# A change to a kernel

A Trainium2 kernel in Tile. Each change is traced through the code before it is run; then its result is given, and at the end why.

## The inputs

From the reference program:

~~~python
D_MODEL = 1024
BATCH = 1
SEQ = 512
DEPTH = 1
DEC_BATCH = 8
DEC_SEQ = 4
PAST_LEN = 2048
PAGE_SIZE = 128
D_ATT = D_MODEL // 2
D_SSM = D_MODEL - D_ATT
HEAD_DIM = 64
N_HEADS = D_ATT // HEAD_DIM
SSM_GROUP = 16
N_SSM_GROUPS = D_SSM // SSM_GROUP
SSM_STATE = 64
BRANCHES = ((128, 1), (512, 4), (2048, 16))
W_MAX = max(w for w, _ in BRANCHES)
N_BUCKETS = 32
MAX_DISTANCE = W_MAX
D_FF = ((8 * D_MODEL // 3 + 127) // 128) * 128
D_PLE = 256
D_IN = 3 * D_ATT + D_SSM
BLOCK_Q = 128
EPS = 1e-6
NEG = -1e30
kernel_name = 'hybrid_dilated_attn_s5_decoder_step'
_drawn_inputs = setup_inputs
def setup_inputs(seed: int = 0) -> dict:
    key = jax.random.key(seed)
    ks = iter(jax.random.split(key, 40))
    f32 = jnp.float32
    def nrm(shape, scale):
        return scale * jax.random.normal(next(ks), shape, f32)
    def gain(shape):
        return 1.0 + 0.05 * jax.random.normal(next(ks), shape, f32)
    cache_len = min(W_MAX, PAST_LEN)
    G, N, I = N_SSM_GROUPS, SSM_STATE, SSM_GROUP
    return {
        'x_prompt': nrm((BATCH, SEQ, D_MODEL), 1.0),
        'x_sample': nrm((DEC_BATCH, DEC_SEQ, D_MODEL), 1.0),
        'p_prompt': nrm((DEPTH, BATCH, SEQ, D_PLE), 1.0),
        'p_sample': nrm((DEPTH, DEC_BATCH, DEC_SEQ, D_PLE), 1.0),
        'cache_k': nrm((DEPTH, DEC_BATCH, cache_len, N_HEADS, HEAD_DIM), 1.0),
        'cache_v': nrm((DEPTH, DEC_BATCH, cache_len, N_HEADS, HEAD_DIM), 1.0),
        'state_ssm_re': nrm((DEPTH, DEC_BATCH, G, N), 0.1),
        'state_ssm_im': nrm((DEPTH, DEC_BATCH, G, N), 0.1),
        'rel_bias': nrm((N_BUCKETS, N_HEADS), 0.5),
        'w_in': nrm((DEPTH, D_MODEL, D_IN), D_MODEL ** -0.5),
        'w_out': nrm((DEPTH, D_MODEL, D_MODEL), D_MODEL ** -0.5),
        'norm_mix': gain((DEPTH, D_MODEL)),
        'norm_att_out': gain((DEPTH, D_ATT)),
        'norm_ssm_out': gain((DEPTH, D_SSM)),
        'norm_ffn': gain((DEPTH, 2, D_MODEL)),
        'ffn_w_gate': nrm((DEPTH, 2, D_MODEL, D_FF), D_MODEL ** -0.5),
        'ffn_w_up': nrm((DEPTH, 2, D_MODEL, D_FF), D_MODEL ** -0.5),
        'ffn_w_down': nrm((DEPTH, 2, D_FF, D_MODEL), D_FF ** -0.5),
        'ssm_a_re': -0.5 * jnp.exp(nrm((DEPTH, G, N), 0.02)),
        'ssm_a_im': jnp.pi * jnp.arange(N, dtype=f32)[None, None, :] + nrm((DEPTH, G, N), 0.02),
        'ssm_log_dt': jax.random.uniform(next(ks), (DEPTH, G), f32, math.log(1e-3), math.log(1e-1)),
        'ssm_b_re': nrm((DEPTH, G, N, I), (2 * I) ** -0.5),
        'ssm_b_im': nrm((DEPTH, G, N, I), (2 * I) ** -0.5),
        'ssm_c_re': nrm((DEPTH, G, I, N), (2 * N) ** -0.5),
        'ssm_c_im': nrm((DEPTH, G, I, N), (2 * N) ** -0.5),
        'ssm_d': nrm((DEPTH, D_SSM), 1.0),
        'w_glu': nrm((DEPTH, D_SSM, D_SSM), D_SSM ** -0.5),
        'b_glu': nrm((DEPTH, D_SSM), 0.01),
        'norm_ple': gain((DEPTH, D_MODEL)),
        'w_ple_gate': nrm((DEPTH, D_MODEL, D_MODEL), D_MODEL ** -0.5),
        'w_ple_proj': nrm((DEPTH, D_PLE, D_MODEL), D_PLE ** -0.5),
        'norm_final': gain((D_MODEL,)),
    }
def setup_inputs(seed=0):
    import zlib
    import numpy as np
    out = dict(_drawn_inputs(seed))
    spreads = {}
    factors = {'ssm_a_re': 17.137, 'b_glu': 24.797, 'norm_ple': 8.0}
    for name, (base, spread) in spreads.items():
        noise = np.random.default_rng([zlib.crc32(name.encode()), seed]).standard_normal(out[name].shape)
        drawn = base * np.exp(spread * noise) if base else spread * noise
        out[name] = __import__('jax').numpy.asarray(drawn.astype(out[name].dtype))
    for name, factor in factors.items():
        out[name] = (out[name] * factor).astype(out[name].dtype)
    return out
~~~

## The kernel

This version passes the check below. Parts that the changes do not touch are left out, as marked.

~~~python
import math
from contextlib import ExitStack
import numpy as np
import concourse.bass as bass
import concourse.tile as tile
from concourse import mybir
from concourse.masks import make_identity
from concourse._compat import with_exitstack
F32 = mybir.dt.float32
F32R = mybir.dt.float32r
I32 = mybir.dt.int32
AF = mybir.ActivationFunctionType
ALU = mybir.AluOpType
AX = mybir.AxisListType
P = 128
D = 1024
KB = D // P
S = 512
DB, DS = 8, 4
NS = DB * DS
NT = S + NS
HT = NT // 2
FF = 2816
FB = FF // P
DA = 512
HB = DA // P
NH, HD = 8, 64
G, N, I = 32, 64, 16
T = 8
NC = S // T
CC = NC + 2 * DB
CY = NC + DB
PAST = 2048
EPS = 1e-6
NEG = -1e30
BRANCHES = ((128, 1), (512, 4), (2048, 16))
NBUCK = 32
NFAR = 96
# ... lines 39 to 46 stand in the diff
    large = np.minimum(exact + (ratio * (NBUCK - exact)).astype(np.int64), NBUCK - 1)
    return np.where(dist < exact, dist, large)
def _shape_constants():
    oh = np.zeros((NBUCK + 1, OHC), np.float32)
    def put(cols, dist, branches):
        dist = np.asarray(dist, np.int64)
        cnt = np.zeros(dist.shape, np.int64)
        for b in branches:
            w, d = BRANCHES[b]
            cnt += (dist >= 0) & (dist <= w) & (dist % d == 0)
# ... lines 57 to 67 left out
    for t in range(DS):
        put(OHB + t * P + p, P + t - p, (0,))
        bt = np.arange(NS)
# ... lines 71 to 80 left out
def decoder_step(ctx: ExitStack, tc: tile.TileContext, a: dict, o: list):
    nc = tc.nc
    V, A, PE, SP, Q = nc.vector, nc.scalar, nc.tensor, nc.sync, nc.gpsimd
    def dram(t, off, dims):
        return bass.AP(tensor=t.tensor, offset=t.offset + off, ap=dims)
    base = ctx.enter_context(tc.tile_pool(name="base", bufs=1))
    wpool = ctx.enter_context(tc.tile_pool(name="wpool", bufs=1))
    small = ctx.enter_context(tc.tile_pool(name="small", bufs=2))
    dpool = ctx.enter_context(tc.tile_pool(name="dpool", bufs=1, space=bass.MemoryType.DRAM))
    def sb(pool, shape, name, dt=F32, **kw):
        return pool.tile(shape, dt, name=name, **kw)
    qD = dpool.tile([NS, DA], F32, name="qD")
    btD = dpool.tile([NH, P, 641], F32, name="btD")
    rvD = dpool.tile([NH, 640], F32, name="rvD")
    pD = dpool.tile([8, P, 512], F32, name="pD")
    coD = dpool.tile([8, P, 576], F32, name="coD")
    mD = dpool.tile([P, G, P], F32, name="mD")
    tabD = dpool.tile([4, P, 512], F32, name="tabD")
    ident = sb(base, [P, P], "ident")
# ... lines 100 to 106 left out
    gains = sb(base, [P, 6, KB], "gains")
    x = sb(base, [P, KB, NT], "x")
    xh = [sb(base, [P, HB, NT], f"xh{i}", F32R) for i in range(2)]
    xl = [sb(base, [P, HB, NT], f"xl{i}", F32R) for i in range(2)]
# ... lines 111 to 113 left out
    bglu = sb(base, [P, HB], "bglu")
    dsk = sb(base, [P, HB], "dsk")
    bfar = sb(base, [P, NH], "bfar")
    bnear = sb(base, [P, NH], "bnear")
    bb1 = sb(base, [P, DS, NH], "bb1")
    bnew = sb(base, [NS, DB, DS, NH], "bnew")
    h0 = sb(base, [P, 2, DB, 16], "h0")
    hA = sb(base, [P, 2, DB, 16], "hA")
    r8 = sb(base, [P, 16], "r8")
    hfin = sb(base, [P, 2, 16], "hfin")
    hs = sb(base, [P, 2, DB, 16], "hs")
    wlist, wsplit = [], []
    def wplan(src, nk):
        wlist.append((src, nk))
# ... lines 128 to 134 stand in the diff
            lo = wpool.tile([P, 8, P], F32R, name="wlo", bufs=WB)
            V.tensor_tensor(lo[:, :nk, :], raw[:, :nk, :], hi[:, :nk, :].bitcast(F32), ALU.subtract)
            wsplit.append((hi, lo))
    wused = [0]
    def wtile():
        while len(wsplit) < WB - 1:
            n = len(wsplit)
            wemit()
            if len(wsplit) == n:
                break
        w = wsplit.pop(0)
        wused[0] += 1
        return w
    def wsrc(w, ncol, k0, nk, c0):
        return dram(w, k0 * P * ncol + c0, [[ncol, P], [P * ncol, nk], [1, P]])
    def mm3(ps, w, k, zh, zl, first, last):
        hi, lo = w
        for n, (wt, z) in enumerate(((hi, zh), (hi, zl), (lo, zh))):
            for h in range(2):
                PE.matmul(ps[:, h, :HT], wt[:, k, :], z[:, h * HT:(h + 1) * HT],
                          start=first and n == 0, stop=last and n == 2)
    def xk(k):
        return xh[k // HB][:, k % HB, :], xl[k // HB][:, k % HB, :]
    def v2(ap):
        return ap.rearrange("p (h n) -> p h n", h=2)
# ... lines 160 to 174 left out
    class Stat:
        def __init__(self, n):
            self.n = n
            self.acc = sb(small, [P, NT], "sacc", bufs=2)
            self.k = 0
        def add(self, src):
            if self.k == 0:
                A.activation(self.acc, src, AF.Square)
            else:
                sq = tmp()
                A.activation(sq, src, AF.Square)
                V.tensor_add(self.acc, self.acc, sq)
            self.k += 1
        def finish(self):
            pt = psm()
            for i in range(4):
                PE.matmul(pt[:, i:i + 1], self.acc[:, i * P:(i + 1) * P], ones[:, 0:1], start=True, stop=True)
            PE.matmul(pt[:NS, 4:5], self.acc[:, S:], ones[:, 0:1], start=True, stop=True)
            ms = sb(small, [P, 4, 5], "ms")
            V.memset(ms[:, 0, 4:5], 1.0)
            V.tensor_scalar(ms[:, 0, 0:4], pt[:, 0:4], 1.0 / self.n, EPS, ALU.mult, ALU.add)
            V.tensor_scalar(ms[:NS, 0, 4:5], pt[:NS, 4:5], 1.0 / self.n, EPS, ALU.mult, ALU.add)
            rsqrt_small(ms[:, 0, :], ms[:, 1, :], ms[:, 2, :], ms[:, 3, :])
            pb = psm2()
            for i in range(5):
                w = P if i < 4 else NS
                dg = sb(small, [P, P], "diag", bufs=2)
                V.tensor_scalar(dg[:w, :w], ident[:w, :w], ms[:w, 3, i:i + 1], None, ALU.mult)
                PE.matmul(flat(pb)[:, i * P:i * P + w], ones[:w, :], dg[:w, :w], start=True, stop=True)
            rb = sb(small, [P, NT], "rstd", bufs=2)
            A.copy(rb, flat(pb)[:, :NT])
            return rb
# ... lines 207 to 215 left out
    def split_gain(src, g, hi, lo):
        A.activation(hi, src, AF.Copy, scale=g)
        V.scalar_tensor_tensor(lo, src, g, hi.bitcast(F32), ALU.mult, ALU.subtract)
    def split(src, hi, lo):
        A.copy(hi, src)
        V.tensor_tensor(lo, src, hi.bitcast(F32), ALU.subtract)
    cur = {}
    def tmp():
        return cur["s2"].tile([P, NT], F32, name="s2", tag="s2")
    def s2(shape, name, dt=F32):
        return cur["s2"].tile(shape, dt, name=name, tag="s2")
    def psm(shape=None, name="sm"):
        return cur["sm"].tile(shape or [P, 512], F32, name=name, tag="sm")
    def psm2():
        return cur["acc"].tile([P, 2, 512], F32, name="acc", tag="acc")
    acc = psm2
    def phase(st, n_acc, n_sm, n_s2):
        cur["acc"] = st.enter_context(tc.tile_pool(name="psA", bufs=n_acc, space=bass.MemoryType.PSUM))
        cur["sm"] = st.enter_context(tc.tile_pool(name="psS", bufs=n_sm, space=bass.MemoryType.PSUM))
        cur["s2"] = st.enter_context(tc.tile_pool(name="tmps", bufs=n_s2))
    FG = ((0, 11), (11, 11))
    def ffn_plan(idx):
        wg, wu, wd = (a[n][0, idx] for n in ("ffn_w_gate", "ffn_w_up", "ffn_w_down"))
        for f0, nf in FG:
            for f in range(nf):
                for w in (wg, wu):
                    wplan(wsrc(w, FF, 0, KB, (f0 + f) * P), KB)
            n1 = (nf + 1) // 2
            for m in range(KB):
                for k0, nk in ((0, n1), (n1, nf - n1)):
                    wplan(wsrc(wd, D, f0 + k0, nk, m * P), nk)
    def ffn(idx, hpool, rstd, after_x, work):
        for gi, (f0, nf) in enumerate(FG):
            hh = sb(hpool, [P, nf, NT], "hh", F32R, bufs=1)
            hl = sb(hpool, [P, nf, NT], "hl", F32R, bufs=1)
            for f in range(nf):
                pg = acc()
                w = wtile()
                for k in range(KB):
                    mm3(pg, w, k, *xk(k), k == 0, k == KB - 1)
                g1 = tmp()
                V.tensor_tensor(v2(g1), pg[:, :, :HT], v2(rstd()), ALU.mult)
                A.activation(g1, g1, AF.Silu)
                pu = acc()
                w = wtile()
                for k in range(KB):
                    mm3(pu, w, k, *xk(k), k == 0, k == KB - 1)
                u1 = tmp()
                V.tensor_tensor(v2(u1), pu[:, :, :HT], v2(rstd()), ALU.mult)
                V.tensor_tensor(u1, u1, g1, ALU.mult)
                split(u1, hh[:, f, :], hl[:, f, :])
                some_copy()
                work()
            n1 = (nf + 1) // 2
            for m in range(KB):
                ps = acc()
                for k0, nk in ((0, n1), (n1, nf - n1)):
                    w = wtile()
                    for k in range(nk):
                        kk = k0 + k
                        mm3(ps, w, k, hh[:, kk, :], hl[:, kk, :], kk == 0, kk == nf - 1)
                V.scalar_tensor_tensor(v2(x[:, m, :]), ps[:, :, :HT], 0.5, v2(x[:, m, :]), ALU.mult, ALU.add)
# ... lines 278 to 281 left out
    def next_norm(gidx, st):
        def f(m):
            st.add(x[:, m, :])
            zh, zl = xk(m)
            split_gain(x[:, m, :], gains[:, gidx, m:m + 1], zh, zl)
        return f
    class Lazy:
        def __init__(self, st):
            self.st, self.v = st, None
        def __call__(self):
            if self.v is None:
                self.v = self.st.finish()
            return self.v
    ffn_plan(0)
    for m in (0, 1, 2, 3, 12, 13, 14, 15, 4, 5, 6, 7, 8, 9, 10, 11):
        wplan(wsrc(a["w_in"][0], 2048, 0, KB, m * P), KB)
    for m in range(4):
        wplan(wsrc(a["w_glu"][0], DA, 0, 4, m * P), 4)
    for half in (1, 0):
        for m in range(KB):
            wplan(wsrc(a["w_out"][0], D, 4 * half, 4, m * P), 4)
    ffn_plan(1)
    for m in range(KB):
        wplan(wsrc(a["w_ple_proj"][0], D, 0, 2, m * P), 2)
        wplan(wsrc(a["w_ple_gate"][0], D, 0, KB, m * P), KB)
    def setup(pool, s4):
        V.tensor_reduce(sel_h, ident.rearrange("p (x h) -> p h x", h=NH), AX.X, ALU.add)
        V.tensor_reduce(sel_t, ident.rearrange("p (t x) -> p t x", x=NH), AX.X, ALU.add)
        V.tensor_reduce(sel_i, ident.rearrange("p (g i) -> p i g", i=I), AX.X, ALU.add)
        oh = sb(pool, [NBUCK + 1, OHC], "oh")
        Q.dma_start(oh, a["const_oh"])
        bm = sb(pool, [NS, DB], "bm")
        Q.dma_start(bm, a["const_bm"])
        rel = sb(pool, [NBUCK + 1, NH], "rel")
        V.memset(rel, 1.0)
        Q.dma_start(rel[:NBUCK, :], a["rel_bias"])
        ps = psm()
# ... lines 319 to 332 left out
        for c0, n in ((0, 512), (512, 128)):
# ... lines 334 to 347 left out
        ps = psm()
# ... lines 349 to 392 left out
        sh, ch = col(), col()
        V.scalar_tensor_tensor(e1, zi, -1.0, zi, ALU.mult, ALU.max)
        A.activation(sh, zi, AF.Sin, scale=0.5)
        A.activation(ch, e1, AF.Sin, scale=-0.5, bias=halfpi)
        uc, us = col(), col()
# ... lines 398 to 410 left out
        def cmul(xr, xi, ar, ai, br, bi, t1, t2, neg_im=False):
# ... lines 412 to 459 left out
        for c4 in range(4):
# ... lines 461 to 487 left out
        for c4 in range(4):
# ... lines 489 to 515 left out
        for _ in range(3):
# ... lines 517 to 526 left out
        for hf in range(2):
            r_ = slice(8 * hf, 8 * hf + 8)
            tab = [s2([P, 8, NC], "tab") for _ in range(2)]
            t1, t2 = s2([P, 8, 32], "tt"), s2([P, 8, 32], "tt")
# ... lines 531 to 534 left out
            for k in (1, 2, 4, 8, 16, 32):
# ... lines 536 to 538 left out
                br, bi = (tab[i][:, :, k:k + 1].to_broadcast([P, 8, n]) for i in range(2))
# ... lines 540 to 550 left out
        t1, t2 = s2([P, DB, 16], "ht"), s2([P, DB, 16], "ht")
# ... lines 552 to 554 left out
    with ExitStack() as st:
# ... lines 556 to 564 left out
        ps = psm()
# ... lines 566 to 570 left out
        for i in range(5):
            w = P if i < 4 else NS
            for hf in range(2):
                xt = s2([P, 512], "xt")
                src = a["x_prompt"] if i < 4 else a["x_sample"]
# ... lines 576 to 579 left out
                dst = x[:, 4 * hf:4 * hf + 4, i * P:i * P + w]
                if n % 2:
                    V.tensor_copy(dst, ps[:, :, :w])
                else:
                    A.copy(dst, ps[:, :, :w])
                n += 1
        st0 = Stat(D)
        f = next_norm(0, st0)
        for m in range(KB):
            f(m)
        gen = setup(spool, None)
        def work():
            next(gen, None)
        st1 = Stat(D)
        r0 = Lazy(st0)
        ffn(0, hpool, r0, next_norm(1, st1), work)
        for _ in gen:
# ... lines 597 to 607 stand in the diff
        vt = sb(big, [P, 4, DA], "vt")
# ... lines 609 to 657 stand in the diff
                    for g in range(4):
# ... lines 659 to 679 stand in the diff
                cr, ci = tab[0][:, r_, :], tab[1][:, r_, :]
                V.tensor_tensor(t1, pss[0][:, :, :NC], cr, ALU.mult)
                V.tensor_tensor(t2, pss[1][:, :, :NC], ci, ALU.mult)
                V.tensor_tensor(gs[0][:, r_, :], t1, t2, ALU.add)
                V.tensor_tensor(t1, pss[1][:, :, :NC], cr, ALU.mult)
                V.tensor_tensor(t2, pss[0][:, :, :NC], ci, ALU.mult)
                V.tensor_tensor(gs[1][:, r_, :], t1, t2, ALU.subtract)
                for i in range(2):
# ... lines 688 to 701 stand in the diff
                V.tensor_copy(hfin[:, i, R_], H[i][:, :, NC])
                V.memset(H[i][:, :, 0], 0.0)
                V.tensor_copy(H[i][:, :, NC:CY], h0[:, i, :, R_].rearrange("p b r -> p r b"))
            yield
            for bl in range(2):
                prb = 2 * hf + bl
# ... lines 708 to 718 stand in the diff
                        PE.matmul(pss[gp][:, r, :], UC[:, 8 * bl + 2 * r + gp, 0:CY], mm[:, 2 * r + gp, :],
                                  start=True, stop=False)
                    for i in range(2):
                        for gp in range(2):
                            pr = slice(64 * gp, 64 * gp + 64)
                            PE.matmul(pss[gp][:, r, :], H[i][pr, 4 * bl + r, 0:CY], om[i][pr, r, :],
                                      start=False, stop=i == 1)
# ... lines 726 to 733 stand in the diff
                        PE.transpose(ps[:, t, :], ys[:, 4 * th + t].rearrange("c g o -> c (g o)"), ident[:CY, :CY])
                    A.copy(z[:, :S].rearrange("p (c t) -> p t c", t=T)[:, 4 * th:4 * th + 4, :], ps[:, :, :NC])
# ... lines 736 to 844 stand in the diff
                for m in range(4):
# ... lines 846 to 868 stand in the diff
            V.tensor_tensor(mx[:NFAR], mx[:NFAR], fs(0, NFAR), ALU.max)
# ... lines 870 to 876 stand in the diff
            pm = psm()
# ... lines 878 to 904 stand in the diff
                PE.matmul(po[32 * b4:32 * b4 + 32, :], sc[:, 2, b4], vb[b4], start=True, stop=False)
            for b4 in range(4):
                PE.matmul(po[32 * b4:32 * b4 + 32, :], sc[:NS, 3, b4], vs, start=False, stop=False)
            for fi_, (src, np_, pz_) in enumerate(((far, NFAR, pz0), (near, P, pz1))):
# ... lines 909 to 947 stand in the diff
        for i in range(2):
            PE.transpose(ps[:, P * (i + 1):P * (i + 2)], hs[:, i].rearrange("p b r -> p (b r)"), ident)
        so = s2([P, 3 * P], "so")
        A.copy(so[:32, :P], ps[:32, :P])
        A.copy(so[:, P:], ps[:, P:3 * P])
        for i in range(2):
            SP.dma_start(dram(o[4 + i], 0, [[P, 16], [1, P]]), so[16 * i:16 * i + 16, :P])
            SP.dma_start(dram(o[8 + i], 0, [[P, P], [1, P]]), so[:, P * (i + 1):P * (i + 2)])
    with ExitStack() as st:
        phase(st, 3, 2, 8)
        st3 = Stat(D)
        with ExitStack() as st_h:
            hpool = st_h.enter_context(tc.tile_pool(name="hpool2", bufs=1))
# ... lines 961 to 967 left out
        for i in range(5):
            w = P if i < 4 else NS
            pt = s2([P, 256], "pt")
            src = a["p_prompt"] if i < 4 else a["p_sample"]
# ... lines 972 to 982 left out
        for m in range(KB):
# ... lines 984 to 987 left out
            pg = acc()
# ... lines 989 to 1028 left out
        with tc.manual_schedule(engines=ENG):
# ... lines 1030 to 1044 left out
~~~

## The check

Each version is built for the chip and then run in the instruction-level simulator with its race detector on. The run must end, and the outputs must be finite and agree with the reference within bounds. A version can fail by a data race, a semaphore race, a deadlock, NaN or inf, wrong values, a read of memory that it has not written, or a refusal by the build. The simulator fills memory that was never written with NaN and refuses most reads of bytes that still belong to an earlier tile. Tile gives a tile its slot at its first write; tiles of one tag take their slots in the order in which the code first writes them, while other ready work may be reordered; a deadlock over slots is found when the kernel is built.

## Change 1, to the kernel above

~~~diff
--- before.py
+++ after.py
@@ -39,8 +39,10 @@
 OHF, OHN, OHB, OHW, OHP = 0, 96, 224, 736, 864
 OHC = OHP + 640
 WB = 3
+RB = 3
 TS = True
 ENG = {mybir.EngineType.SP}
+MIX = {mybir.EngineType.PE, mybir.EngineType.Pool, mybir.EngineType.DVE, mybir.EngineType.Activation}
 def _bucket(dist):
     exact = NBUCK // 2
     ratio = np.log(np.maximum(dist, 1) / exact) / np.log(2048 / exact)
@@ -128,7 +130,7 @@
     def wemit():
         if len(wsplit) + wused[0] < len(wlist):
             src, nk = wlist[len(wsplit) + wused[0]]
-            raw = wpool.tile([P, 8, P], F32, name="raw", bufs=4)
+            raw = wpool.tile([P, 8, P], F32, name="raw", bufs=RB)
             SP.dma_start(raw[:, :nk, :], src)
             hi = wpool.tile([P, 8, P], F32R, name="whi", bufs=WB)
             A.copy(hi[:, :nk, :], raw[:, :nk, :])
@@ -597,11 +599,15 @@
             pass
     st2 = Stat(D)
     with ExitStack() as st:
-        phase(st, 2, 4, 12)
+        st.enter_context(tc.manual_schedule(engines=MIX))
+        phase(st, 2, 4, 6)
         big = st.enter_context(tc.tile_pool(name="big", bufs=1))
         s4p = st.enter_context(tc.tile_pool(name="s4p", bufs=6))
         f5p = st.enter_context(tc.tile_pool(name="f5p", bufs=2))
+        sp5 = st.enter_context(tc.tile_pool(name="sp5", bufs=7))
         s4 = lambda shape, name: s4p.tile(shape, F32, name=name, tag="s4")
+        kq = s4
+        s5 = lambda shape, name: sp5.tile(shape, F32, name=name, tag="s5")
         rstd = Lazy(st1)
         qT = sb(big, [P, HB, NT], "qT")
         kT = sb(big, [P, HB, NT], "kT")
@@ -609,49 +615,59 @@
         vs = sb(big, [NS, DA], "vs")
         qbd = sb(big, [P, HB, DB, 8], "qbd")
         V.memset(qbd, 0.0)
-        def proj(m):
+        f2 = lambda t: t.rearrange("p a b -> p (a b)")
+        def proj():
             ps = acc()
             w = wtile()
             for k in range(KB):
                 mm3(ps, w, k, *xk(k), k == 0, k == KB - 1)
             return ps
-        for m in range(4):
-            ps = proj(m)
+        def cmul_(xr, xi, ar, ai, br, bi, t1, t2):
+            V.tensor_tensor(t1, ar, br, ALU.mult)
+            V.tensor_tensor(t2, ai, bi, ALU.mult)
+            V.tensor_tensor(xr, t1, t2, ALU.subtract)
+            V.tensor_tensor(t1, ar, bi, ALU.mult)
+            V.tensor_tensor(t2, ai, br, ALU.mult)
+            V.tensor_tensor(xi, t1, t2, ALU.add)
+        def q_tile(m):
+            ps = proj()
             V.scalar_tensor_tensor(v2(qT[:, m, :]), ps[:, :, :HT], 0.125, v2(rstd()), ALU.mult, ALU.mult)
-        pq = psm([NS, 512])
-        for m in range(4):
-            PE.transpose(pq[:, m * P:(m + 1) * P], qT[:, m, S:], ident)
-        qs = s2([NS, 512], "qs")
-        A.copy(qs, pq)
-        SP.dma_start(qD, qs)
-        for e in range(2):
-            pr = slice(64 * e, 64 * e + 64)
-            A.copy(qbd[pr, :, :, 4 * e:4 * e + 4], qT[pr, :, S:].rearrange("p m (b t) -> p m b t", b=DB))
+        def q_rows():
+            pq = psm([NS, 512])
+            for m in range(4):
+                PE.transpose(pq[:, m * P:(m + 1) * P], qT[:, m, S:], ident)
+            qs = s2([NS, 512], "qs")
+            A.copy(qs, pq)
+            Q.dma_start(qD, qs)
+            for e in range(2):
+                pr = slice(64 * e, 64 * e + 64)
+                A.copy(qbd[pr, :, :, 4 * e:4 * e + 4], qT[pr, :, S:].rearrange("p m (b t) -> p m b t", b=DB))
+        us = {}
         zt = {}
+        def u_tile(hf, bl):
+            if bl == 0:
+                u = us[hf] = f5p.tile([P, 2, T, CC], F32, name="u", tag="u")
+                V.memset(u[:, :, 4:8, NC:CY], 0.0)
+                V.memset(u[:, :, 0:4, CY:], 0.0)
+            ps = proj()
+            ub = us[hf][:, bl]
+            for h in range(2):
+                n0, n1 = h * HT, min((h + 1) * HT, S)
+                V.tensor_tensor(ub[:, :, n0 // T:n1 // T].rearrange("p s c -> p c s"),
+                                ps[:, h, :n1 - n0].rearrange("p (c s) -> p c s", s=T),
+                                rstd()[:, n0:n1].rearrange("p (c s) -> p c s", s=T), ALU.mult)
+            for s0, c0 in ((0, NC), (4, CY)):
+                V.tensor_tensor(ub[:, s0:s0 + 4, c0:c0 + DB].rearrange("p s c -> p c s"),
+                                ps[:, 1, S - HT:HT].rearrange("p (c s) -> p c s", s=DS),
+                                rstd()[:, S:].rearrange("p (c s) -> p c s", s=DS), ALU.mult)
         def s5_half(hf):
-            u = f5p.tile([P, 2, T, CC], F32, name="u", tag="u")
-            V.memset(u[:, :, 4:8, NC:CY], 0.0)
-            V.memset(u[:, :, 0:4, CY:], 0.0)
-            for bl in range(2):
-                ps = proj(12 + 2 * hf + bl)
-                ub = u[:, bl]
-                for h in range(2):
-                    n0, n1 = h * HT, min((h + 1) * HT, S)
-                    V.tensor_tensor(ub[:, :, n0 // T:n1 // T].rearrange("p s c -> p c s"),
-                                    ps[:, h, :n1 - n0].rearrange("p (c s) -> p c s", s=T),
-                                    rstd()[:, n0:n1].rearrange("p (c s) -> p c s", s=T), ALU.mult)
-                for s0, c0 in ((0, NC), (4, CY)):
-                    V.tensor_tensor(ub[:, s0:s0 + 4, c0:c0 + DB].rearrange("p s c -> p c s"),
-                                    ps[:, 1, S - HT:HT].rearrange("p (c s) -> p c s", s=DS),
-                                    rstd()[:, S:].rearrange("p (c s) -> p c s", s=DS), ALU.mult)
-            yield
             UC = f5p.tile([P, 16, CC], F32, name="UC", tag="UC")
             for bl in range(2):
                 U = s4([CC, 8, T, I], "U")
                 for sh in range(2):
                     ps = psm([CC, 4, P])
                     for kk in range(4):
-                        PE.transpose(ps[:, kk, :], u[:, bl, 7 - (4 * sh + kk), :], ident)
+                        PE.transpose(ps[:, kk, :], us[hf][:, bl, 7 - (4 * sh + kk), :], ident)
                     A.copy(U[:, :, 4 * sh:4 * sh + 4, :], ps.rearrange("c k (g i) -> c g k i", i=I))
                 for gh in range(2):
                     ps = psm([P, 4, CC])
@@ -659,21 +675,21 @@
                         PE.transpose(ps[:, g, :], U[:, 4 * gh + g].rearrange("c k i -> c (k i)"), ident[:CC, :CC])
                     A.copy(UC[:, 8 * bl + 4 * gh:8 * bl + 4 * gh + 4, :], ps)
                 yield
-            tab = [s2([P, 8, NC], "tab") for _ in range(2)]
+            tab = [s5([P, 8, NC], "tab") for _ in range(2)]
             for i in range(2):
-                SP.dma_start(tab[i].rearrange("p a b -> p (a b)"), tabD[2 * hf + i])
-            gs = [s2([P, 8, NC], "gs") for _ in range(2)]
+                Q.dma_start(f2(tab[i]), tabD[2 * hf + i])
+            gs = [s5([P, 8, NC], "gs") for _ in range(2)]
             for qd in range(2):
                 c4 = 2 * hf + qd
-                pc = [s2([P, 4, 2, N], "pc") for _ in range(2)]
                 pss = []
                 for i in range(2):
-                    SP.dma_start(pc[i].rearrange("p a b c -> p (a b c)"), pD[2 * c4 + i])
+                    pc = s5([P, 4, 2, N], "pc")
+                    Q.dma_start(pc.rearrange("p a b c -> p (a b c)"), pD[2 * c4 + i])
                     ps = psm([P, 4, CC])
                     pss.append(ps)
                     for r in range(4):
                         for gp in range(2):
-                            PE.matmul(ps[64 * gp:64 * gp + 64, r, :], pc[i][:, r, gp, :],
+                            PE.matmul(ps[64 * gp:64 * gp + 64, r, :], pc[:, r, gp, :],
                                       UC[:, 8 * qd + 2 * r + gp, :], start=True, stop=True)
                 r_ = slice(4 * qd, 4 * qd + 4)
                 t1, t2 = s2([P, 4, NC], "rt"), s2([P, 4, NC], "rt")
@@ -688,14 +704,13 @@
                     V.tensor_tensor(hs[:, i, :, 4 * c4:4 * c4 + 4], pss[i][:, :, CY:].rearrange("p r b -> p b r"),
                                     hA[:, i, :, 4 * c4:4 * c4 + 4], ALU.add)
                 yield
-            dk = s2([P, 8, NC], "dk")
+            dk = s5([P, 8, NC], "dk")
             R_ = slice(8 * hf, 8 * hf + 8)
             V.tensor_copy(dk, r8[:, R_][:, :, None].to_broadcast([P, 8, NC]))
             V.memset(dk[:, :, 0], 0.0)
-            f2 = lambda t: t.rearrange("p a b -> p (a b)")
             for i in range(2):
                 V.tensor_tensor_scan(f2(gs[i]), f2(dk), f2(gs[i]), 0.0, ALU.mult, ALU.add)
-            H = [s2([P, 8, CY + 2], "H") for _ in range(2)]
+            H = [s5([P, 8, CY + 2], "H") for _ in range(2)]
             t1, t2 = s2([P, 8, NC], "rt"), s2([P, 8, NC], "rt")
             cmul_(H[0][:, :, 1:NC + 1], H[1][:, :, 1:NC + 1], gs[0], gs[1], tab[0], tab[1], t1, t2)
             for i in range(2):
@@ -708,11 +723,11 @@
                 ys = s4([CY, T, 8, I], "ys")
                 om = []
                 for i in range(2):
-                    t_ = s2([P, 4, T * I], "om")
-                    SP.dma_start(t_, coD[2 * prb + i].rearrange("p (r l) -> p r l", r=4)[:, :, I:])
+                    t_ = s5([P, 4, T * I], "om")
+                    Q.dma_start(t_, coD[2 * prb + i].rearrange("p (r l) -> p r l", r=4)[:, :, I:])
                     om.append(t_)
                 mm = s4([P, 8, P], "mm")
-                SP.dma_start(mm.rearrange("p g o -> p (g o)"), dram(mD, prb * 8 * P, [[G * P, P], [1, 8 * P]]))
+                Q.dma_start(f2(mm), dram(mD, prb * 8 * P, [[G * P, P], [1, 8 * P]]))
                 pss = [psm([CY, 4, P]) for _ in range(2)]
                 for r in range(4):
                     for gp in range(2):
@@ -726,8 +741,9 @@
                 for gp in range(2):
                     A.activation(ys.rearrange("c t (r g) o -> c g r t o", g=2)[:, gp],
                                  pss[gp].rearrange("c r (t o) -> c r t o", o=I), AF.Gelu_apprx_tanh)
-                z = s2([P, NT], "z")
-                zt[prb] = z
+                if bl == 0:
+                    zt[hf] = f5p.tile([P, 2, NT], F32, name="z", tag="u")
+                z = zt[hf][:, bl, :]
                 for th in range(2):
                     ps = psm([P, 4, CY])
                     for t in range(4):
@@ -736,109 +752,101 @@
                     if th == 0:
                         A.copy(z[:, S:].rearrange("p (b t) -> p t b", t=DS), ps[:, :, NC:])
                 yield
-        def cmul_(xr, xi, ar, ai, br, bi, t1, t2):
-            V.tensor_tensor(t1, ar, br, ALU.mult)
-            V.tensor_tensor(t2, ai, bi, ALU.mult)
-            V.tensor_tensor(xr, t1, t2, ALU.subtract)
-            V.tensor_tensor(t1, ar, bi, ALU.mult)
-            V.tensor_tensor(t2, ai, br, ALU.mult)
-            V.tensor_tensor(xi, t1, t2, ALU.add)
-        gA, gB = s5_half(0), s5_half(1)
-        next(gA)
-        next(gB)
-        for _ in gA:
-            pass
-        def rows_out(get, dst, keep):
-            for i in range(5):
-                w = P if i < 4 else NS
-                ps = psm([P, 512])
-                for m in range(4):
-                    PE.transpose(ps[:w, m * P:(m + 1) * P], get(m)[:, i * P:i * P + w], ident)
-                t_ = keep(i)
-                A.copy(t_, ps[:w, :])
-                if i < 4:
-                    SP.dma_start(dram(dst[0], i * P * DA, [[DA, w], [1, DA]]), t_)
-                else:
-                    SP.dma_start(dram(dst[1], 2044 * DA, [[PAST * DA, DB], [DA, DS], [1, DA]]), t_)
-        for m in range(4):
-            ps = proj(4 + m)
+        scs = [sb(big, [P, 4, 4, 32], f"sc{i}") for i in range(2)]
+        def k_tile(m):
+            ps = proj()
             V.tensor_tensor(v2(kT[:, m, :]), ps[:, :, :HT], v2(rstd()), ALU.mult)
-        rows_out(lambda m: kT[:, m, :], (o[2], o[6]), lambda i: s2([P if i < 4 else NS, 512], "ko"))
-        for _ in gB:
-            pass
-        vT = []
-        for m in range(4):
-            ps = proj(8 + m)
+        def rows(src, dst):
+            ps = psm([P, 4, P])
+            for i in range(4):
+                PE.transpose(ps[:, i, :], src[:, i * P:(i + 1) * P], ident)
+            A.copy(dst, ps)
+        def k_rows(m):
+            t_ = s2([P, 4, P], "ko")
+            rows(kT[:, m, :], t_)
+            SP.dma_start(dram(o[2], m * P, [[DA, P], [P * DA, 4], [1, P]]), t_)
+            if m == 3:
+                ps = psm([NS, 512])
+                for j in range(4):
+                    PE.transpose(ps[:, j * P:(j + 1) * P], kT[:, j, S:], ident)
+                t_ = s2([NS, 512], "ks")
+                A.copy(t_, ps)
+                SP.dma_start(dram(o[6], 2044 * DA, [[PAST * DA, DB], [DA, DS], [1, DA]]), t_)
+                for gr in range(2):
+                    pw = [psm([NS, 4, 16], "pw") for _ in range(2)]
+                    for h in range(NH):
+                        pr = slice(64 * (h % 2), 64 * (h % 2) + 64)
+                        PE.matmul(pw[h % 2][:, h // 2, :], kT[pr, h // 2, S:], qT[pr, h // 2, S + 16 * gr:S + 16 * gr + 16],
+                                  start=True, stop=True)
+                    for e in range(2):
+                        V.tensor_tensor(scs[gr][:NS, 3].rearrange("p b (t h) -> p (b t) h", h=NH)[:, :, e::2],
+                                        pw[e].rearrange("p h t -> p t h"),
+                                        bnew[:, 4 * gr:4 * gr + 4].rearrange("p b t h -> p (b t) h")[:, :, e::2], ALU.add)
+        def v_tile(m):
+            ps = proj()
             t_ = tmp()
             V.tensor_tensor(v2(t_), ps[:, :, :HT], v2(rstd()), ALU.mult)
-            vT.append(t_)
-        rows_out(lambda m: vT[m], (o[3], o[7]), lambda i: vt[:, i, :] if i < 4 else vs)
-        ssm_st = Stat(DA)
-        for kb in range(4):
-            split(zt[kb], xh[0][:, kb, :], xl[0][:, kb, :])
-        for m in range(4):
-            ps = acc()
-            w = wtile()
-            for k in range(4):
-                mm3(ps, w, k, xh[0][:, k, :], xl[0][:, k, :], k == 0, k == 3)
-            sg = tmp()
-            A.activation(v2(sg), ps[:, :, :HT], AF.Sigmoid, bias=bglu[:, m:m + 1])
-            V.tensor_tensor(sg, sg, zt[m], ALU.mult)
-            ssm_st.add(sg)
-            split_gain(sg, gains[:, 4, 4 + m:5 + m], xh[1][:, m, :], xl[1][:, m, :])
-        att = [s2([P, NT], "att") for _ in range(4)]
-        for hp in range(4):
-            po = psm([P, 512], "po")
-            bt = []
-            for e in range(2):
-                t_ = s2([P, 512], "bt")
-                SP.dma_start(t_, dram(btD, (2 * hp + e) * P * 641 + 127, [[640, P], [1, 512]]))
-                bt.append(t_)
-            for i in range(4):
-                w = (i + 1) * P
-                pts = []
+            rows(t_, vt[:, :, m * P:(m + 1) * P])
+            ps = psm([NS, P])
+            PE.transpose(ps, t_[:, S:], ident)
+            A.copy(vs[:, m * P:(m + 1) * P], ps)
+            if m == 3:
+                SP.dma_start(dram(o[3], 0, [[DA, P], [P * DA, 4], [1, DA]]), vt)
+                SP.dma_start(dram(o[7], 2044 * DA, [[PAST * DA, DB], [DA, DS], [1, DA]]), vs)
+        att = qT
+        def attention():
+            for hp in range(4):
+                bt = []
                 for e in range(2):
-                    pr = slice(64 * e, 64 * e + 64)
-                    ps = psm()
-                    PE.matmul(ps[:, :w], qT[pr, hp, i * P:(i + 1) * P], kT[pr, hp, 0:w], start=True, stop=True)
-                    L = s2([P, 512], "L")
-                    mn = sb(small, [P, 4], "mn", bufs=4)
-                    V.tensor_tensor_reduce(L[:, :w], ps[:, :w], bt[e][:, 512 - w:], -1.0, 3e38, ALU.add, ALU.min,
-                                           mn[:, 0:1])
-                    A.activation(L[:, :w], L[:, :w], AF.Exp, scale=-1.0, bias=mn[:, 0:1], accum_out=mn[:, 1:2])
-                    V.reciprocal(mn[:, 2:3], mn[:, 1:2])
-                    V.tensor_scalar(L[:, :w], L[:, :w], mn[:, 2:3], None, ALU.mult)
-                    ps = psm()
+                    t_ = s5([P, 512], "bt")
+                    Q.dma_start(t_, dram(btD, (2 * hp + e) * P * 641 + 127, [[640, P], [1, 512]]))
+                    bt.append(t_)
+                for i in range(4):
+                    w = (i + 1) * P
+                    pts = []
+                    for e in range(2):
+                        pr = slice(64 * e, 64 * e + 64)
+                        ps = psm()
+                        PE.matmul(ps[:, :w], qT[pr, hp, i * P:(i + 1) * P], kT[pr, hp, 0:w], start=True, stop=True)
+                        L = s5([P, 512], "L")
+                        mn = sb(small, [P, 4], "mn", bufs=4)
+                        V.tensor_tensor_reduce(L[:, :w], ps[:, :w], bt[e][:, 512 - w:], -1.0, 3e38, ALU.add, ALU.min,
+                                               mn[:, 0:1])
+                        A.activation(L[:, :w], L[:, :w], AF.Exp, scale=-1.0, bias=mn[:, 0:1], accum_out=mn[:, 1:2])
+                        V.reciprocal(mn[:, 2:3], mn[:, 1:2])
+                        V.tensor_scalar(L[:, :w], L[:, :w], mn[:, 2:3], None, ALU.mult)
+                        ps = psm()
+                        for j in range(i + 1):
+                            PE.transpose(ps[:, j * P:(j + 1) * P], L[:, j * P:(j + 1) * P], ident)
+                        pt = s5([P, 512], "pt")
+                        A.copy(pt[:, :w], ps[:, :w])
+                        pts.append(pt)
+                    po = psm([P, P], "po")
                     for j in range(i + 1):
-                        PE.transpose(ps[:, j * P:(j + 1) * P], L[:, j * P:(j + 1) * P], ident)
-                    pt = s2([P, 512], "pt")
-                    A.copy(pt[:, :w], ps[:, :w])
-                    pts.append(pt)
-                for j in range(i + 1):
-                    for e in range(2):
-                        h = 2 * hp + e
-                        PE.matmul(po[64 * e:64 * e + 64, i * P:(i + 1) * P], vt[:, j, h * HD:(h + 1) * HD],
-                                  pts[e][:, j * P:(j + 1) * P], start=j == 0, stop=j == i)
-            A.copy(att[hp][:, :S], po)
+                        for e in range(2):
+                            h = 2 * hp + e
+                            PE.matmul(po[64 * e:64 * e + 64, :], vt[:, j, h * HD:(h + 1) * HD],
+                                      pts[e][:, j * P:(j + 1) * P], start=j == 0, stop=j == i)
+                    A.copy(att[:, hp, i * P:(i + 1) * P], po)
+                    yield
         ck, cv = a["cache_k"], a["cache_v"]
         def far(src, b, j0, n=2):
             return dram(src, (b * PAST + j0) * DA, [[16 * DA, NFAR], [1, n * DA]])
         def near(src, b, j0, n=2):
             return dram(src, (b * PAST + 1536 + j0) * DA, [[4 * DA, P], [1, n * DA]])
-        for gr in range(2):
-            sc = s2([P, 4, 4, 32], "sc")
-            pb1 = psm([P, 4, NH, DS], "pb1")
-            for b4 in range(4):
-                b = 4 * gr + b4
+        def sample_scores():
+            for b in range(DB):
+                sc, b4 = scs[b // 4], b % 4
                 for jh in range(2):
-                    qb = s4([P, 2 * DA], "qb")
-                    SP.dma_start(qb, dram(qD, (b * DS + 2 * jh) * DA, [[0, P], [1, 2 * DA]]))
+                    qb = kq([P, 2 * DA], "qb")
+                    Q.dma_start(qb, dram(qD, (b * DS + 2 * jh) * DA, [[0, P], [1, 2 * DA]]))
                     for fi_, (src, np_) in enumerate(((far, NFAR), (near, P))):
-                        kk = s4([P, 2 * DA], "kk")
+                        kk = kq([P, 2 * DA], "kk")
                         SP.dma_start(kk[:np_, :], src(ck, b, 2 * jh))
                         V.tensor_tensor(kk[:np_, :], kk[:np_, :], qb[:np_, :], ALU.mult)
                         V.tensor_reduce(sc[:np_, fi_, b4, 16 * jh:16 * jh + 16],
                                         kk[:np_, :].rearrange("p (x d) -> p x d", d=HD), AX.X, ALU.add)
+                    yield
                 kb1 = s2([P, 512], "kb1")
                 SP.dma_start(kb1, dram(ck, (b * PAST + 1920) * DA, [[DA, P], [1, DA]]))
                 ps = psm()
@@ -846,23 +854,17 @@
                     PE.transpose(ps[:, m * P:(m + 1) * P], kb1[:, m * P:(m + 1) * P], ident)
                 kt1 = s2([P, 4, P], "kt1")
                 A.copy(kt1, ps.rearrange("p (m k) -> p m k", m=4))
+                pb1 = psm([P, NH, DS], "pb1")
                 for m in range(4):
-                    PE.matmul(pb1[:, b4, 2 * m:2 * m + 2, :], kt1[:, m, :], qbd[:, m, b, :], start=True, stop=True)
-            pw = [psm([NS, 4, 16], "pw") for _ in range(2)]
-            for h in range(NH):
-                pr = slice(64 * (h % 2), 64 * (h % 2) + 64)
-                PE.matmul(pw[h % 2][:, h // 2, :], kT[pr, h // 2, S:], qT[pr, h // 2, S + 16 * gr:S + 16 * gr + 16],
-                          start=True, stop=True)
+                    PE.matmul(pb1[:, 2 * m:2 * m + 2, :], kt1[:, m, :], qbd[:, m, b, :], start=True, stop=True)
+                V.tensor_tensor(sc[:, 2, b4].rearrange("p (t h) -> p t h", h=NH), pb1.rearrange("p h t -> p t h"),
+                                bb1, ALU.add)
+        def sample_out(gr):
+            sc = scs[gr]
             s3 = lambda i, n=P: sc[:n, i].rearrange("p b (t h) -> p (b t) h", h=NH)
             bq = lambda t, n: t[:n, None, :].to_broadcast([n, 16, NH])
             V.tensor_tensor(s3(0, NFAR), s3(0, NFAR), bq(bfar, NFAR), ALU.add)
             V.tensor_tensor(s3(1), s3(1), bq(bnear, P), ALU.add)
-            for b4 in range(4):
-                V.tensor_tensor(sc[:, 2, b4].rearrange("p (t h) -> p t h", h=NH), pb1[:, b4].rearrange("p h t -> p t h"),
-                                bb1, ALU.add)
-            for e in range(2):
-                V.tensor_tensor(s3(3, NS)[:, :, e::2], pw[e].rearrange("p h t -> p t h"),
-                                bnew[:, 4 * gr:4 * gr + 4].rearrange("p b t h -> p (b t) h")[:, :, e::2], ALU.add)
             fs = lambda i, n=P: sc[:n, i].rearrange("p b x -> p (b x)")
             mx = s2([P, P], "mx")
             V.tensor_tensor(mx, fs(1), fs(2), ALU.max)
@@ -870,7 +872,7 @@
             V.tensor_tensor(mx[:NS], mx[:NS], fs(3, NS), ALU.max)
             ps = psm()
             PE.transpose(ps[:, :P], mx, ident)
-            m1 = sb(small, [P, 4], "mn", bufs=4)
+            m1 = sb(small, [P, 4], "m1", bufs=2)
             V.tensor_reduce(m1[:, 0:1], ps[:, :P], AX.X, ALU.max)
             dg = sb(small, [P, P], "diag", bufs=2)
             V.tensor_scalar(dg, ident, m1[:, 0:1], None, ALU.mult)
@@ -878,27 +880,29 @@
             PE.matmul(pm[:, :P], ones, dg, start=True, stop=True)
             for i, n_ in ((0, NFAR), (1, P), (2, P), (3, NS)):
                 V.tensor_tensor(fs(i, n_), fs(i, n_), pm[:n_, :P], ALU.subtract)
+            yield
             pz0 = s4([P, 4, 160], "pz0")
             pz1 = s4([P, 4, 160], "pz1")
             V.memset(pz0, 0.0)
             V.memset(pz1, 0.0)
             dv = lambda t, n: t[:n].rearrange("p b (t x) -> p b t x", x=40)[:, :, :, 0:8]
-            A.activation(dv(pz0, NFAR), sc[:NFAR, 0].rearrange("p b (t h) -> p b t h", h=NH), AF.Exp)
-            A.activation(dv(pz1, P), sc[:, 1].rearrange("p b (t h) -> p b t h", h=NH), AF.Exp)
+            s4v = lambda i, n=P: sc[:n, i].rearrange("p b (t h) -> p b t h", h=NH)
+            A.activation(dv(pz0, NFAR), s4v(0, NFAR), AF.Exp)
+            A.activation(dv(pz1, P), s4v(1), AF.Exp)
             A.activation(fs(2), fs(2), AF.Exp)
             A.activation(fs(3, NS), fs(3, NS), AF.Exp)
             su = s2([P, 4, 4, 8], "su")
-            s4v = lambda i, n=P: sc[:n, i].rearrange("p b (t h) -> p b t h", h=NH)
             V.tensor_tensor(su, s4v(2), dv(pz1, P), ALU.add)
             V.tensor_tensor(su[:NFAR], su[:NFAR], dv(pz0, NFAR), ALU.add)
             V.tensor_tensor(su[:NS], su[:NS], s4v(3, NS), ALU.add)
             ps = psm()
             PE.matmul(ps[:, 0:1], su.rearrange("p b t h -> p (b t h)"), ones[:, 0:1], start=True, stop=True)
             V.reciprocal(m1[:, 1:2], ps[:, 0:1])
+            yield
             po = psm([P, 512], "po")
             vb = []
             for b4 in range(4):
-                t_ = s2([P, 512], "vb")
+                t_ = kq([P, 512], "vb")
                 SP.dma_start(t_, dram(cv, ((4 * gr + b4) * PAST + 1920) * DA, [[DA, P], [1, DA]]))
                 vb.append(t_)
             for b4 in range(4):
@@ -909,39 +913,91 @@
                 for jh in range(2):
                     vv = []
                     for b4 in range(4):
-                        t_ = s4([P, 2, DA], "vv")
-                        SP.dma_start(t_[:np_].rearrange("p a b -> p (a b)"), src(cv, 4 * gr + b4, 2 * jh))
+                        t_ = kq([P, 2, DA], "vv")
+                        SP.dma_start(f2(t_[:np_]), src(cv, 4 * gr + b4, 2 * jh))
                         vv.append(t_)
                     for j in range(2):
                         for b4 in range(4):
                             c = 32 * (2 * jh + j)
                             PE.matmul(po[32 * b4:32 * b4 + 32, :], pz_[:np_, b4, c:c + 32], vv[b4][:np_, j, :],
                                       start=False, stop=fi_ == 1 and jh == 1 and j == 1)
+                    yield
             rv = s2([P, NH, HD], "rvv")
             V.scalar_tensor_tensor(rv, po.rearrange("p (h d) -> p h d", d=HD), m1[:, 1:2],
                                    sel_h[:, :, None].to_broadcast([P, NH, HD]), ALU.mult, ALU.mult)
             pf = psm([P, 4, 16], "pf")
             for m in range(4):
                 PE.matmul(pf[:, m, :], rv[:, 2 * m:2 * m + 2, :].rearrange("p h d -> p (h d)"), sel_t, start=True, stop=True)
-            for m in range(4):
-                V.tensor_copy(att[m][:, S + 16 * gr:S + 16 * gr + 16], pf[:, m, :])
-        rs_s = ssm_st.finish()
+            V.tensor_copy(att[:, :, S + 16 * gr:S + 16 * gr + 16], pf)
+            yield
+        ssm_st = Stat(DA)
+        def z_split(kb):
+            split(zt[kb // 2][:, kb % 2, :], xh[0][:, kb, :], xl[0][:, kb, :])
+        def glu(m):
+            ps = acc()
+            w = wtile()
+            for k in range(4):
+                mm3(ps, w, k, xh[0][:, k, :], xl[0][:, k, :], k == 0, k == 3)
+            sg = tmp()
+            A.activation(v2(sg), ps[:, :, :HT], AF.Sigmoid, bias=bglu[:, m:m + 1])
+            V.tensor_tensor(sg, sg, zt[m // 2][:, m % 2, :], ALU.mult)
+            ssm_st.add(sg)
+            split_gain(sg, gains[:, 4, 4 + m:5 + m], xh[1][:, m, :], xl[1][:, m, :])
+        rs = {}
+        def out_tile(half, m):
+            ps = acc()
+            w = wtile()
+            for k in range(4):
+                mm3(ps, w, k, xh[half][:, k, :], xl[half][:, k, :], k == 0, k == 3)
+            t_ = tmp()
+            V.tensor_tensor(v2(t_), ps[:, :, :HT], v2(rs[half]()), ALU.mult)
+            V.tensor_tensor(x[:, m, :], x[:, m, :], t_, ALU.add)
+        def run(*gens):
+            for g_ in gens:
+                next(g_, None)
+        SQ, SA, SB, AT = sample_scores(), s5_half(0), s5_half(1), attention()
+        OG = [sample_out(0), sample_out(1)]
+        for m in range(4):
+            q_tile(m)
+        q_rows()
+        u_tile(0, 0)
+        u_tile(0, 1)
+        run(SQ)
+        run(SA, SA)
+        u_tile(1, 0)
+        run(SQ, SA)
+        u_tile(1, 1)
+        run(SQ, SA)
+        run(SB, SB)
+        for m in range(4):
+            k_tile(m)
+            k_rows(m)
+            run(SQ, SA, SB)
+        for m in range(4):
+            v_tile(m)
+            run(SQ, SQ, SA, SB)
+        for m in range(4):
+            z_split(m)
+        for m in range(4):
+            glu(m)
+            run(AT, SQ)
+        rs[1] = Lazy(ssm_st)
+        for m in range(KB):
+            out_tile(1, m)
+            run(AT, SQ, AT, OG[0])
+        for _ in SQ:
+            pass
+        for g_ in (AT, OG[0], OG[1]):
+            for _ in g_:
+                pass
         att_st = Stat(DA)
         for m in range(4):
-            att_st.add(att[m])
-            split_gain(att[m], gains[:, 4, m:m + 1], xh[0][:, m, :], xl[0][:, m, :])
-        rs_a = Lazy(att_st)
-        for half, rs in ((1, lambda: rs_s), (0, rs_a)):
-            for m in range(KB):
-                ps = acc()
-                w = wtile()
-                for k in range(4):
-                    mm3(ps, w, k, xh[half][:, k, :], xl[half][:, k, :], k == 0, k == 3)
-                t_ = tmp()
-                V.tensor_tensor(v2(t_), ps[:, :, :HT], v2(rs()), ALU.mult)
-                V.tensor_tensor(x[:, m, :], x[:, m, :], t_, ALU.add)
+            att_st.add(att[:, m, :])
+            split_gain(att[:, m, :], gains[:, 4, m:m + 1], xh[0][:, m, :], xl[0][:, m, :])
+        rs[0] = Lazy(att_st)
         f = next_norm(2, st2)
         for m in range(KB):
+            out_tile(0, m)
             f(m)
         ps = psm()
         PE.transpose(ps[:32, :P], hfin.rearrange("p i r -> p (i r)"), ident)
~~~

### Trace

1. Hunks in order.
- Constants: `RB = 3`, and `MIX` names PE, Pool, DVE and Activation.
- `raw` goes from 4 to 3 slots.
- The middle phase: `manual_schedule(engines=MIX)`, tag `s2` from 12 to 6 slots, a new pool `sp5` with tag `s5` and 7 slots, and `kq = s4`.
- Projections become `q_tile`, `q_rows` and `u_tile`. The `qD` store moves to Q, and `u` is kept in `us`.
- `s5_half`: `tab`, `gs`, `pc`, `dk`, `H` and `om` move from `s2` to `s5`, and their loads move to Q. `z` becomes one two-block tile of tag `u`.
- K, V, attention and sample work become functions and generators. `scs` holds the scores for both groups, and `att = qT`.
- A driver interleaves `SQ`, `SA`, `SB`, `AT` and `OG`.

2. PSUM. `phase(st, 2, 4, 6)` gives 2 accumulators of 2 banks and 4 `sm` tiles of 1 bank, 8 banks in all, as before. `pb1` shrinks to [128, 8, 4] and `po` in attention to [128, 128]. Both fit one bank.

3. SBUF growth. The old `s2` slot was sized by `H`, 8·74·4 = 2368 bytes, and 12 of them are 28416. The new `s2` is sized by NT = 544 floats, 2176 bytes, and 6 are 13056. `sp5` adds 7·2368 = 16576, `scs` adds 2·2048 = 4096, and `raw` gives back 4096. The net is about +1.2 KiB. The full total cannot be formed because declarations are left out. The printed lines show no overflow.

4. Does `z` under tag `u` overwrite a live `u`? Two slots hold `us[0]` and `us[1]`. `us[0]` is last read by the transposes before the second yield of `SA`, and `z` of half 0 is first written later, in its `bl == 0` block. `us[1]` is likewise finished before z of half 1. Sizes: [128, 2, 8, 80] against [128, 2, 544], so the slot is large enough. The suspicion closes on those reads.

5. Does `att = qT` destroy queries? Attention block (hp, i) reads `qT[pr, hp, i*P:(i+1)*P]` for both `e`, then `A.copy(att[:, hp, i*P:(i+1)*P], po)` writes that same block, which no later block reads. Columns S onward are read by `q_rows` and `k_rows(3)`, both traced before `sample_out`. This one closes.

6. Tag `s4`, 6 slots, in `sample_out`: `pz0`, `pz1` and four `vb` make exactly 6. The four `vb` are last read by the first matmuls, and then four `vv` follow. By the first `OG[0]` step, `SQ` has had 3 + 4 + 8 + 4 + 1 = 20 calls against 16 yields, so it has finished. It takes no `s4` slot there, and its scores for group 0 are written.

7. Yields of one `s5_half`, numbered: 1 and 2 after the two `UC` halves; 3 after `tab`×2, `gs`×2 and the two `pc` of qd 0; 4 after the two `pc` of qd 1; 5 after `dk`, the scans, `H`×2 and the memsets; 6 and 7 after the two output blocks, each with two `om`.

8. Alone, does half 0 fit 7 slots of `s5`? Step 3 holds at most tab 2 + gs 2 + pc 2 = 6. Step 4's two `pc` fit in the seventh slot and one that a finished `pc` released. Step 5 holds tab 2 + gs 2 + dk 1 + H 2 = 7. It fits exactly. After step 5 only the two `H` remain live.

9. The driver by hand. `run(SA, SA)` gives SA steps 1 and 2. `run(SQ, SA)` twice gives SA 3 and 4. `run(SB, SB)` gives SB 1 and 2. In the k loop with m=0, `run(SQ, SA, SB)` gives SA 5, then SB 3. With m=1 it gives SA 6, then SB 4. With m=2 it gives SA 7, then SB 5.

10. Slots at the end of m=0. `H` of half 0 is live: the output blocks read `H[i][pr, 4 * bl + r, 0:CY]` for bl 0 and 1, so it holds 2 slots until SA step 7. SB step 3 has loaded `tab`×2 by Q DMA, and `cmul_(H[0]..., gs[0], gs[1], tab[0], tab[1], ...)` reads them in SB step 5. It has also written `gs[0][:, r_, :]` and `gs[1][:, r_, :]` for qd 0, read by the scans and the same `cmul_`. That is 4 more, 6 held. Its two `pc` drain after the matmuls.

11. Now SA step 6 at m=1. `t_ = s5([P, 4, T * I], "om")` with `Q.dma_start(t_, ...)` runs twice before any matmul of the block. The first `om` takes slot 7. Can the second reuse it? The matmuls with `om[i][pr, r, :]` run for r = 0..3 and i = 0, 1. At r=0 the i=1 matmul already needs `om[1]`, while `om[0]` is still needed at r=1..3. Both must be live together: 2 + 4 + 2 = 8 against `bufs=7`.

12. Could anything held be freed first? `H` of half 0 needs both output blocks of SA, the first of which waits for `om[1]`. `tab` and `gs` of half 1 need SB step 5, which needs SB step 4. That step's `pc` tiles are first written after `om[1]`, by the tag's write order, and their Q loads also stand behind the blocked `om[1]` load under manual scheduling on Pool. `H` of half 1 comes later still in the same tag. The cycle is closed: `om[1]` waits for a slot whose release waits for `om[1]`.

13. Can reordering avoid it? SP is not in this phase's `MIX`, but every `s5` load is on Q, and first writes within one tag keep code order. No schedule brings SB step 5 before SA step 6. `dk` of half 0 does not help, because it was already counted as released.

14. Attention later needs at most bt 2 + L 2 + pt 2 = 6 of `s5`, which would fit, but the order never reaches it.

15. Weighing. Aliasing of `qT` and of tag `u`, the PSUM count and `s4` all hold. The `s5` demand of 8 live tiles in 7 slots is certain on every schedule and is met when slots are assigned at build time, before any data is computed. The forecast is a slot deadlock.

Verdict before the run: it deadlocks (chance of passing: 4 in 100).

### Result

The version deadlocked.

~~~text
DeadlockException: Deadlock detected!
Tile om_5817 (needed by I-5818, InstDMACopy from kernel.py::727) is waiting for a slot of tag 's5' of pool 'sp5' (bufs=7); all of that tag's slots are held by H_5671, H_5672, gs_5691, gs_5692, om_5815, tab_5687, tab_5688.
If the tiles on a line above must be live at the same time, raise bufs= for their tag or give some of them another tag.
  line 1098, in kernel: run_tile(nc, args, outs)
  line 1084, in run_tile: with tile.TileContext(nc, schedule_with_timeline_sim=TS) as tc:
~~~

## Trying a fix

Step 11 found it: the message's `H`, `tab` and `gs` pairs plus one `om` fill `bufs=7` before the second `om`. A repair must keep half 1 out until `SA` finishes. Separately, `f(0)` overwrites `xh[0]`, which `out_tile(0, 1)` still reads.

~~~diff
--- before.py
+++ after.py
@@ -973,5 +973,5 @@
             k_tile(m)
             k_rows(m)
-            run(SQ, SA, SB)
+            run(SQ, SA if m < 3 else SB)
         for m in range(4):
             v_tile(m)
@@ -999,4 +999,5 @@
         for m in range(KB):
             out_tile(0, m)
+        for m in range(KB):
             f(m)
         ps = psm()
~~~

`SA` takes steps 5 to 7 at m = 0 to 2, `SB` step 3 at m = 3 and steps 4 to 7 in the V loop, before `z_split`. At most six `s5` tiles are then live. `SQ` keeps its 15 calls before `glu`, and no pool grows. The second edit keeps `xh[0]` whole for all eight `out_tile(0, m)`. The remaining risk is an SBUF total resting on left-out lines, or a race that the deadlock hid. Chance of passing: 74 in 100.

The patched version passed the check.

The run passed both edits together, so neither is proven alone; no run isolated the `xh[0]` overwrite, which is read from the code. The patched version was not run on a chip. The patch cures the fault. It gives up interleaving `SA` steps 5 to 7 with `SB`, and interleaving `f(m)` with `out_tile(0, m)`. "A repair must keep half 1 out until `SA` finishes" is false: an eighth `s5` slot or another tag for `om` would also break the cycle, if SBUF has room.

## Why change 1 failed

The deciding rule is that tiles of one tag are first written in code order, so a later half's tiles cannot free their slots through work that stands behind a blocked first write. It comes from the check text. Before the change, `for _ in gA:` ran half 0 to its end before half 1 went past its first yield, and `s2` had 12 slots.

A second fault is visible in the code, though no run showed it alone. A buffer that several output tiles read whole may be overwritten only after the last of them. Each `out_tile(0, m)` reads all four blocks of `xh[0]`, but `f(m)` writes block m of it for m = 0 to 3. Tile keeps that program order, so `out_tile(0, 1)` would read the next norm's block 0 in place of the attention's: wrong values, with no race to report. The kernel before the change finished every output tile before it called `f(m)`.

On a chip. The build stops while the instructions are being ordered, so no program exists and nothing reaches a chip.

The trace in hindsight. The forecast was right. Step 11 decided it, on the live set of step 10 and the driver count of step 9; step 12 closed the cycle. Step 8 counts `dk` beside both `H` tiles, but the scans are its last use and come before `H` is first written, so seven overstates the live need there; this does not touch the verdict. The trace did not look at the final loop, where `f(m)` writes `xh[0]` between output tiles.

Step 3 rested on left-out declarations, as it said; the patched version has the same pools and tiles, and its pass shows that they fit. The failing run did not test steps 4, 5, 6 and 14. The patched version leaves alone the `qT` aliasing, the `z` tile under tag `u`, the PSUM counts, the `s4` use and the attention use of `s5`, and its pass supports those closings under the simulator.

To carry over. When generators that draw on one tag are interleaved, count the tiles each one keeps live across its yields at every driver trip, then add what the resumed one must hold together. A half that fits 7 slots alone can need 8 beside the tiles another half has parked. When two loops are merged, check also that no trip overwrites what a later trip still reads.
